# A change to a kernel

A Trainium2 kernel in raw Bass. Each change is traced through the code before it is run; then its result is given, and at the end why.

## The inputs

From the reference program:

~~~python
D_MODEL = 1024
BATCH = 1
SEQ = 256
DEPTH = 1
HEAD_DIM = 64
N_HEADS_A = D_MODEL // (2 * HEAD_DIM)
N_HEADS_B = D_MODEL // (2 * HEAD_DIM)
WIDTH_A = N_HEADS_A * HEAD_DIM
WIDTH_B = N_HEADS_B * HEAD_DIM
MIX_WIDTH = WIDTH_A + WIDTH_B
N_IDX_HEADS = 8
IDX_DIM = 64
TOPK_MAX = 256
D_FF = 2816
N_BUCKETS = 32
MAX_DISTANCE = 128
SPARSE_BLOCK = 32
SB_BLOCK = 128
N_SUBLAYERS = 3
N_MOD = 3 * N_SUBLAYERS
EPS = 1e-6
IN_SIZES = [WIDTH_A, WIDTH_A, WIDTH_A, N_IDX_HEADS * IDX_DIM, IDX_DIM, N_IDX_HEADS,
            WIDTH_B, WIDTH_B, WIDTH_B]
IN_COLS = sum(IN_SIZES)
IN_SPLITS = list(np.cumsum(IN_SIZES)[:-1])
DEPTH_2 = 2
N_A = DEPTH_2 // 2
N_B = DEPTH_2 - N_A
DIFF_HEADS = 8
DIFF_HEAD_DIM = 64
DIFF_V_DIM = 2 * DIFF_HEAD_DIM
DIFF_QK_WIDTH = DIFF_HEADS * 2 * DIFF_HEAD_DIM
DIFF_V_WIDTH = DIFF_HEADS * DIFF_V_DIM
MLA_HEADS = 8
MLA_NOPE = 128
MLA_ROPE = 64
MLA_V = 128
Q_LORA = 384
KV_LORA = 256
D_FF_2 = 4 * D_MODEL
ROPE_THETA = 10000.0
SUBLN_EPS = 1e-5
def setup_inputs(seed=0):
    out = dict(first_inputs(seed))
    for name, value in second_inputs(seed + 1).items():
        if name != "x":
            out[name + "_2"] = value
    return out
def setup_inputs(seed=0):
    import zlib
    import numpy as np
    out = dict(_drawn_inputs(seed))
    spreads = {}
    factors = {'g_out_b': 3.159,
     'attn_norm_g_2': 3.169,
     'lambda_q2_2': 8.0,
     'lambda_k2_2': 6.884,
     'subln_g_2': 4.569,
     'kv_in_norm_g_2': 8.0,
     'kv_norm_g_2': 8.0,
     'q_norm_g_2': 8.0,
     'mlp_norm_g_2': 2.743,
     'final_norm_g_2': 7.879,
     'lambda_q1_2': 6.194,
     'lambda_k1_2': 3.055}
    for name, (base, spread) in spreads.items():
        noise = np.random.default_rng([zlib.crc32(name.encode()), seed]).standard_normal(out[name].shape)
        drawn = base * np.exp(spread * noise) if base else spread * noise
        out[name] = __import__('jax').numpy.asarray(drawn.astype(out[name].dtype))
    for name, factor in factors.items():
        out[name] = (out[name] * factor).astype(out[name].dtype)
    return out
~~~

## The kernel

This version passes the check below. Parts that the changes do not touch are left out, as marked.

~~~python
from contextlib import ExitStack
import numpy as np
import concourse.bass as bass
from concourse import mybir
P = 128
D = 1024
T = 256
UW = 1024
CW = 2 * UW
NR = 5
NS = 5
NEG = -float(2 ** 100)
# ... lines 13 to 84 left out
    def do(self, op, *after):
        self.wait(*after)
        self.count += 1
        op(self.engine).then_inc(self.sem, 1)
        return self.sem, self.count
# ... lines 90 to 100 left out
        self.ap, self.free = ap, []
class Rooms:
    def __init__(self, items):
        self.items = list(items)
    def take(self):
        return self.items.pop(0)
    def give(self, room, *after):
        room.free = list(after)
        self.items.append(room)
class Side:
    def __init__(self, width):
        self.width, self.waiting, self.active, self.patient = width, [], [], []
    def add(self, part, when=lambda: True, last=False):
        self.waiting.append((part, when))
        if last:
            self.patient.append(part)
    def step(self):
        def advance(parts):
            for part in parts:
                if next(part, self) is self:
# ... lines 121 to 123 left out
        for _ in range(2):
            if len(self.active) < self.width and self.waiting and self.waiting[0][1]():
                self.active.append(self.waiting.pop(0)[0])
# ... lines 127 to 131 left out
def build(nc, stream, x, c_row, cols, const, g_post, rel, lam, final_g, out):
    plan = stream_plan()
    with ExitStack() as ctx:
        def sb(name, shape, dt=F32, stack=None):
            return (stack or ctx).enter_context(nc.sbuf_tensor(name, shape, dt))
        def sem(name):
            return ctx.enter_context(nc.semaphore(name))
        raw = sb("raw", [P, NR, CW])
        whi = sb("whi", [P, NS, UW], F32R)
        wlo = sb("wlo", [P, NS, UW], F32R)
        h = sb("h", [P, 2, D])
        tmp = sb("tmp", [P, 2, D])
        nhi = sb("nhi", [P, 8, T], F32R)
        nlo = sb("nlo", [P, 8, T], F32R)
        mhi = sb("mhi", [P, 3, T], F32R)
        mlo = sb("mlo", [P, 3, T], F32R)
        sg = sb("sg", [P, 2, T])
        hm = sb("hm", [P, 2, T])
        hhi = sb("hhi", [P, 2, T], F32R)
        hlo = sb("hlo", [P, 2, T], F32R)
        cst = sb("cst", [P, NCONST])
        identr = sb("identr", [P, P], F32R)
        causalr = sb("causalr", [P, P], F32R)
        strictr = sb("strictr", [P, P], F32R)
        selr = sb("selr", [P, 2, T], F32R)
        cl = sb("cl", [P, NCOLS])
        mod = sb("mod", [P, 48])
# ... lines 159 to 165 stand in the diff
        gates = sb("gates", [P, 2, D], stack=early)
        psum = [ctx.enter_context(nc.psum_tensor(f"ps{b}", [P, 512], F32)) for b in range(4, 8)]
        pacc = ctx.enter_context(nc.psum_tensor("pacc", [P, 4, 512], F32))
        scratch = nc.dram_tensor("bias_rows", [8, 384], F32).ap()
        pe = Lane(nc.tensor, sem("s_pe"))
        act = Lane(nc.scalar, sem("s_act"))
        dve = Lane(nc.vector, sem("s_dve"))
        pool = Lane(nc.gpsimd, sem("s_pool"))
        sp = Lane(nc.sync, None)
        s_raw = [sem(f"s_raw{k}") for k in range(NR)]
        banks = Rooms([Room(p[:, :]) for p in psum])
# ... lines 177 to 182 left out
        def const_of(name, rows=P):
            a, b = CONST[name]
            return cst[0:rows, a:b]
# ... lines 186 to 192 left out
        ident, ones = const_of("ident"), const_of("ones")
# ... lines 194 to 205 left out
        t_c = act.load(silu_c[:, :], bass.AP(tensor=c_row.tensor, offset=c_row.offset, ap=[[0, P], [1, D]]), s_cr, 16)
# ... lines 207 to 213 left out
        def ada_unit(m, src, arrived):
            k = ada["n"][m]
            ada["n"][m] += 1
            t = dve.do(lambda e: e.scalar_tensor_tensor(src, src, 1.0, silu_c[:, :], ALU.mult, ALU.mult,
# ... lines 218 to 255 left out
        def products(outs, after, signal=True):
# ... lines 257 to 269 left out
        def put(o, lt, rh, start=False, stop=False, *after):
            pe.quiet(lambda e: e.matmul(o, lt, rh, start=start, stop=stop), *after)
        def put_last(o, lt, rh, start=False, *after):
            return pe.do(lambda e: e.matmul(o, lt, rh, start=start, stop=True), *after)
        def busy(n):
            b = banks.take()
            for k in range(n):
                tk = put_last(b.ap[:, 0:P], identr[:, :], identr[:, :], True, b.free)
            banks.give(b, tk)
# ... lines 279 to 285 left out
        def block_T(o, unit, tiles, parts, after):
            pairs = [(unit.part(t * P, (t + 1) * P), parts.rows(k), parts.t[k]) for k, t in enumerate(tiles)]
# ... lines 288 to 298 left out
        def rows_times(names, chunks, parts, beside=None, held_back=False):
            done = [None, None]
            for n, (name, k) in enumerate(zip(names, chunks)):
                while k not in parts.t:
                    side.step()
                if held_back and n == len(names) - 2:
                    while chunks[-1] not in parts.t:
                        side.step()
                    hold.append(n)
# ... lines 308 to 321 left out
                feed()
            return done
        t_idr = act.do(lambda e: e.activation(identr[:, :], ident, ACT.Copy), t_const)
# ... lines 325 to 334 stand in the diff
            t = dve.do(lambda e: e.tensor_scalar(v, ssq, 1.0 / n, eps, ALU.mult, ALU.add), *after)
            return r, power(r, v, t)
        def normed(src, dst, n, eps, *after):
# ... lines 338 to 340 left out
            return dve.do(lambda e: e.tensor_scalar(dst, src, r, None, ALU.mult), t)
        dg_free = {0: [], 1: []}
        def diagonal(i, r, *after):
            return dve.do(lambda e: e.tensor_scalar(dg[:, i, :], ident, r, None, ALU.mult), *after, dg_free[i])
        def turn(src, chunks, after, by=None):
            held = [banks.take() for _ in range(chunks)]
# ... lines 347 to 358 left out
        def part_scaled(held, outs, *after):
            last = {}
            for step in range(len(held) + len(outs) - 1):
                for n, (parts, scale) in enumerate(outs):
                    c = step - n
                    if 0 <= c < len(held):
                        b, tk = held[c]
                        chunk_parts(parts, c, b, last.get(c, tk), scale(c), *after, give=n == len(outs) - 1)
                        last[c] = parts.t[c][1]
        def chunk_parts(parts, k, b, tk, s=None, *after, give=True):
            hi, lo, o = parts.hi[:, k, :], parts.lo[:, k, :], b.ap[:, 0:T]
            if s is None:
                t1 = act.do(lambda e: e.activation(hi, o, ACT.Copy), tk, *after)
                t2 = dve.do(lambda e: e.tensor_tensor(lo, o, hi.bitcast(F32), ALU.subtract), t1, *after)
            else:
                t1 = act.do(lambda e: e.activation(hi, o, ACT.Copy, scale=s), tk, *after)
                t2 = dve.do(lambda e: e.scalar_tensor_tensor(lo, o, s, hi.bitcast(F32), ALU.mult, ALU.subtract),
                            t1, *after)
            if give:
                banks.give(b, t2)
            parts.t[k] = [t1, t2]
        def part_shifted(held, parts, scale, shift, *after):
            late = None
            for c, source in enumerate(held):
                chunk = shifted_chunk(c, source, parts, scale(c), shift(c), *after)
                next(chunk)
                next(chunk)
                if late is not None:
# ... lines 387 to 389 left out
        def shifted_chunk(c, source, parts, scale, shift, *after, by_act=False):
# ... lines 391 to 393 left out
            t = act.do(lambda e: e.activation(z, o, ACT.Identity, bias=shift, scale=scale), tk, *after)
# ... lines 395 to 444 left out
        def residual(done, slot=None, t_gate=None, norm=True, table=None):
# ... lines 446 to 449 left out
            def squares(i):
                sums[i] = q = new_stat(2)
                for f in range(2):
                    t1[i] = act.do(lambda e: e.activation(tmp[:, i, half[f]], fix[2 * i + f].ap, ACT.Square,
                                                          scale=D ** -0.5, accum_out=q[:, f:f + 1]), done[i][f])
# ... lines 455 to 542 left out
        def feed_forward(name, blocks, gated, parts, extra=None):
            prev, following = None, None
            hp = Parts(hhi, hlo)
            for j in range(blocks + 1):
# ... lines 547 to 575 left out
                if prev is not None:
# ... lines 577 to 579 left out
                    for i in range(2):
# ... lines 581 to 585 left out
                        done.append([products([o], after) for o in outs])
# ... lines 587 to 590 left out
                if extra is not None:
# ... lines 592 to 596 left out
        for i in range(2):
            ssq = new_stat()
            t = act.do(lambda e: e.activation(tmp[:, i, :], h[:, i, :], ACT.Square, accum_out=ssq), t_x)
            r, t = rstd(ssq, D, EPS, t)
            ts.append([diagonal(i, r, t, t_const)])
        zs = []
        open_fix()
        for c, (b, tk) in enumerate(turn(h, 8, ts, True)):
            z = wk[:, 0:6, :].rearrange("p a b -> p (a b)")[:, c * T:(c + 1) * T]
            t = act.do(lambda e: e.activation(z, b.ap[:, 0:T], ACT.Copy), tk)
            banks.give(b, t)
            zs.append((z, t, None))
        close_fix()
        late = None
        for k in range(8):
# ... lines 612 to 617 left out
            if late is not None:
# ... lines 619 to 635 left out
        def modulations(now=False):
            if todo and (todo[0][0], 7) in ada["done"]:
                seen.append(0)
                if now or len(seen) > 2:
                    seen.clear()
                    todo.pop(0)[1]()
# ... lines 642 to 648 stand in the diff
            gate_load(0)
            gate_load(1)
            for _ in range(4):
                yield
            for lane in (pe, dve, pool):
                lane.wait(t_late)
            t_cau = act.do(lambda e: e.activation(causalr[:, :], const_of("causal"), ACT.Copy), t_late)
            t_str = act.do(lambda e: e.activation(strictr[:, :], const_of("strict"), ACT.Copy), t_late)
# ... lines 657 to 659 left out
            b = banks.take()
            tk = put_last(b.ap[0:8, 0:384], wk[0:32, 7, 0:8], const_of("bucket", 32), True, t_rel, b.free)
            t = act.do(lambda e: e.activation(wk[0:8, 6, :], b.ap[0:8, 0:384], ACT.Copy), tk)
            banks.give(b, t)
            t = act.load(scratch, wk[0:8, 6, :], s_sc, 16, t)
            yield
            t_staged = act.load(staged.rearrange("p (h s) -> p h s", h=8), bass.AP(
# ... lines 667 to 669 left out
            for n in range(4):
                b = banks.take()
                tk = put_last(b.ap, const_of("flip"), staged[:, n * 512:(n + 1) * 512], True, t_staged, b.free)
                t = act.do(lambda e: e.activation(table[:, n * 512:(n + 1) * 512], b.ap, ACT.Copy), tk)
                banks.give(b, t)
                got["table"] = t
# ... lines 676 to 681 left out
        while todo[0][0] <= 4:
            modulations(True)
        ts = residual(done, 0, got["g0"], table=with_ln)
        to_parts_shifted(ts, n1, lambda c: sc[1][:, c:c + 1], lambda c: sh[1][:, c:c + 1], got["sh1"], got["sc1"],
# ... lines 686 to 700 stand in the diff
        def transpose_p(p, t_p, by=None):
            b = banks.take()
            for n in range(3):
                o, a = b.ap[:, n * P:(n + 1) * P], p.ap[:, n * P:(n + 1) * P]
                if by is None:
# ... lines 706 to 708 left out
            rooms.give(p, tk)
            pt = rooms.take()
            t = act.do(lambda e: e.activation(pt.ap, b.ap[:, 0:3 * P], ACT.Copy), tk, pt.free)
            banks.give(b, t)
            return pt, t
        def times_v(pt, v, width, *after):
            b = banks.take()
            o = b.ap
            put(o[:, 0:width], pt.ap[:, 0:P], v[0], True, True, *after, b.free)
            put(o[:, width:2 * width], pt.ap[:, P:2 * P], v[0], True, False)
            tk = put_last(o[:, width:2 * width], pt.ap[:, 2 * P:3 * P], v[1])
            rooms.give(pt, tk)
            return b, tk
        def softmax_exp(src, dst, t_src):
# ... lines 723 to 728 left out
            for i in range(2):
                a, w = widths(i)
                toks.append(act.do(lambda e: e.activation(dst.ap[:, a:a + w], src[:, a:a + w], ACT.Exp,
                                                          bias=mx[:, i:i + 1], accum_out=sm[:, i:i + 1]), t, dst.free))
            return sm, toks
        def scaled_out(b, tk, rs, t_rs, width, at):
            for i in range(2):
                t = dve.do(lambda e: e.tensor_scalar(tmp[:, i, at:at + width], b.ap[:, width * i:width * (i + 1)],
                                                     rs[:, i:i + 1], None, ALU.mult), tk, t_rs)
            banks.give(b, t)
            return t
        wi = new_stat(16)
        score = hm
        t_sel = []
        t_a, t_b = [], []
# ... lines 744 to 752 stand in the diff
                for i in range(2):
                    a, w = widths(i)
                    o = score[:, i, 0:w]
                    base = const_of("topk")[:, i * T:i * T + w] if hh == 0 else o
                    t_s[i] = dve.do(lambda e: e.scalar_tensor_tensor(
                        o, rl.ap[:, a:a + w], wi[:, 8 * i + hh:8 * i + hh + 1], base, ALU.mult, ALU.add),
                        t, t_s[i], t_wi[i])
                rooms.give(rl, *t_s)
                if hh % 2:
# ... lines 762 to 768 left out
                yield
            for i in range(2):
                w = P * (i + 1)
# ... lines 772 to 783 stand in the diff
            tab = table.rearrange("p (h s) -> p h s", h=8)
            for i in range(2):
                a, w = widths(i)
                t = dve.do(lambda e: e.tensor_tensor(lg.ap[:, a:a + w], b.ap[:, a:a + w], tab[:, hh, T - w:T],
                                                     ALU.add), tk, lg.free, got["table"])
            banks.give(b, t)
# ... lines 790 to 792 left out
            yield
            pt, t = transpose_p(lg, t_e)
            yield
# ... lines 796 to 807 stand in the diff
            t = act.do(lambda e: e.activation(lg.ap, lg.ap, ACT.Exp, scale=-1.0), t)
            t = act.do(lambda e: e.activation(lg.ap, lg.ap, ACT.Ln, bias=1.0), t)
            t = dve.do(lambda e: e.scalar_tensor_tensor(lg.ap, z, 0.0, lg.ap, ALU.max, ALU.add), t)
            yield
            yield
            b2 = banks.take()
            put(b2.ap[:, 0:T], tri, lg.ap[:, 0:T], True, False, t, b2.free)
            put(b2.ap[:, P:T], ones, lg.ap[:, T:3 * P], False, True)
            tk = put_last(b2.ap[:, T:3 * P], tri, lg.ap[:, T:3 * P], True)
            t = act.do(lambda e: e.activation(lg.ap, z, ACT.Copy), tk)
            banks.give(b, t)
            t = dve.do(lambda e: e.tensor_tensor(lg.ap, lg.ap, b2.ap[:, 0:3 * P], ALU.subtract), t)
            banks.give(b2, t)
# ... lines 821 to 823 left out
            b, tk = times_v(lg, [vb[:, i, 64 * hh:64 * hh + 64] for i in range(2)], 64, t, t_vb)
            t = act.do(lambda e: e.activation(tmp[:, :, 512 + 64 * hh:576 + 64 * hh],
                                              b.ap[:, 0:P].rearrange("p (i w) -> p i w", i=2), ACT.Copy), tk)
            banks.give(b, t)
            t_b.append(t)
        def copied(a, b, n, *after):
            if n % 2:
                return act.do(lambda e: e.activation(a, b, ACT.Copy), *after)
# ... lines 832 to 834 left out
        for i in range(2):
            t1 = copied(va[:, i, :], fix[2 * i].ap, 1, done[i])
            t2 = copied(vb[:, i, :], fix[2 * i + 1].ap, 0, done[i])
            fix[2 * i].free, fix[2 * i + 1].free = [t1], [t2]
            t_va.append(t1)
            t_vb.append(t2)
# ... lines 841 to 843 left out
        for i in range(2):
            b = banks.take()
            pairs = [(n1.tokens(k, i), u.part(k * 72, k * 72 + 72), []) for k in range(8)]
            tk = products([(b.ap[:, 0:72], pairs, True, True)], [*u.ready, *b.free])
            t = dve.do(lambda e: e.tensor_scalar(wi[:, 8 * i:8 * i + 8], b.ap[:, 64:72], 512.0 ** -0.5, None,
                                                 ALU.mult), tk)
            t_wi.append(t)
            t = normed(b.ap[:, 0:64], tmp[:, i, 0:64], 64, EPS, t)
            banks.give(b, t)
            t_kn.append(dve.do(lambda e: e.tensor_copy(tmp[:, i, 64:128], tmp[:, i, 0:64]), t))
        u.release(tk)
        feed()
        def keys_of_index():
            b = banks.take()
            for i in range(2):
                tk = pe.do(lambda e: e.transpose(b.ap[:, i * P:(i + 1) * P], tmp[:, i, 0:P], ident), t_kn[i], b.free)
            t = act.do(lambda e: e.activation(kiT, b.ap[:, 0:T], ACT.Copy, scale=col("kidx_g")), tk)
            banks.give(b, t)
            return t
        side.add(index_part(), lambda: 8 in t_q, last=True)
        for hh in range(8):
            side.add(stick_head(hh), lambda hh=hh: 16 + hh // 2 in t_q)
        for hh in range(8):
            side.add(sparse_head(hh), lambda hh=hh: 4 + hh // 2 in t_q and len(t_sel) == 2)
# ... lines 868 to 873 left out
        def half_norms(a, t_in, free):
            return [half_norm(i, a, t_in, arena[:, free + 512 * i:free + 512 * i + 512]) for i in range(2)]
        half_b = None
        order = [8, 9, 10, 11] + [g + j for j in range(4) for g in (12, 16)] + [g + j for j in range(4) for g in (0, 4)]
        for n, j in enumerate(order):
            b = banks.take()
# ... lines 880 to 891 stand in the diff
            side.step()
# ... lines 893 to 906 stand in the diff
                b = banks.take()
                for i in range(2):
                    tk = pe.do(lambda e: e.matmul(b.ap[:, i * P:(i + 1) * P], tmp[:, i, a + c * P:a + (c + 1) * P],
# ... lines 910 to 913 left out
                t1 = act.do(lambda e: e.activation(hi, o, ACT.Copy, scale=s), tk)
                t2 = dve.do(lambda e: e.scalar_tensor_tensor(lo, o, s, hi.bitcast(F32), ALU.mult, ALU.subtract), t1)
                o1.t[k] = [t1, t2]
                banks.give(b, t2)
        mixed(512, 4, half_b)
        units_done = [0]
        def during_out():
            units_done[0] += 1
            side.step()
# ... lines 923 to 929 stand in the diff
        done = rows_times([("out", k) for k in OUT_ORDER], OUT_ORDER, o1, during_out, held_back=True)
        ts = residual(done, 1, got["g1"], table=with_silu)
        to_parts_shifted(ts, n1, lambda c: sc[0][:, c:c + 1], lambda c: sh[0][:, c:c + 1], got["sh2"], got["sc2"])
# ... lines 933 to 936 left out
        ts = residual(done, 0, got["g2"], table=with_ln)
        early.close()
        n2 = Parts(sb("n2hi", [P, 8, T], F32R), sb("n2lo", [P, 8, T], F32R))
        g8 = mod[:, 32:33]
        t_g8 = dve.do(lambda e: e.tensor_scalar(g8, col("subln_g"), 1.0 - LAMBDA0, None, ALU.mult))
        to_parts(ts, [(n1, lambda c: col("attn_g", c))], first=True)
        cos, sin, rotm = const_of("cos"), const_of("sin"), const_of("rot")
        xs = Rooms([Room(sg[:, n, :]) for n in range(2)])
        ys = Rooms([Room(hm[:, n, :]) for n in range(2)])
        def roped(o, b, tk, s):
            xb, yb = xs.take(), ys.take()
            t = act.do(lambda e: e.activation(xb.ap, b.ap[:, 0:T], ACT.Copy, scale=s), tk, xb.free)
# ... lines 949 to 972 stand in the diff
            for f in range(2):
                t = copied(vd[:, i, f * 512:f * 512 + 512], fix[2 * i + f].ap, f, done[i])
                fix[2 * i + f].free = [t]
                t_v.append(t)
        open_fix()
        t_q = {}
        t_a = []
# ... lines 980 to 990 stand in the diff
                banks.give(b, *t_e)
                parts.append((ex, sm, t_e))
            (x0, s0, t0), (x1, s1, t1) = parts
            r0, r1 = new_stat(2), new_stat(2)
            t0 = dve.do(lambda e: e.reciprocal(r0, s0), t0)
            t1 = dve.do(lambda e: e.reciprocal(r1, s1), t1)
            t1 = dve.do(lambda e: e.tensor_scalar(r1, r1, nl, None, ALU.mult), t1, t_nl)
            ts = []
            for i in range(2):
                a, w = widths(i)
                t = dve.do(lambda e: e.tensor_scalar(x0.ap[:, a:a + w], x0.ap[:, a:a + w], r0[:, i:i + 1], None,
                                                     ALU.mult), t0)
                ts.append(dve.do(lambda e: e.scalar_tensor_tensor(x0.ap[:, a:a + w], x1.ap[:, a:a + w], r1[:, i:i + 1],
                                                                  x0.ap[:, a:a + w], ALU.mult, ALU.add), t, t1))
            rooms.give(x1, *ts)
# ... lines 1006 to 1009 left out
            b, tk = times_v(pt, [vd[:, i, P * hh:P * hh + P] for i in range(2)], P, t, t_v)
            ov, ds, ssq = rooms.take(), rooms.take(), new_stat(2)
            for i in range(2):
                to = (ov, ds)[i]
                t = act.do(lambda e: e.activation(to.ap[:, 2 * P:3 * P], b.ap[:, i * P:i * P + P], ACT.Square,
                                                  accum_out=ssq[:, i:i + 1]), tk, to.free)
            r, t = rstd(ssq, P, 1e-5, t)
            t_ov = dve.do(lambda e: e.tensor_copy(ov.ap[:, 0:T], b.ap[:, 0:T]), t, ov.free)
            banks.give(b, t_ov)
            for i in range(2):
                t = dve.do(lambda e: e.tensor_scalar(ds.ap[:, i * P:i * P + P], ident, r[:, i:i + 1], None, ALU.mult),
                           t, ds.free)
            yield
            b = banks.take()
# ... lines 1024 to 1026 left out
            rooms.give(ov, tk)
            rooms.give(ds, tk)
            chunk_parts(n2, hh, b, tk, g8, t_g8)
        side = Side(5)
        for hh in range(8):
            side.add(diff_head(hh), lambda hh=hh: 8 + hh in t_q)
        pend = None
        for hh in range(8):
            for g in (0, 8):
                b = banks.take()
# ... lines 1037 to 1043 stand in the diff
                pend = (g + hh, rope)
                feed()
                side.step()
        t_q[pend[0]] = next(pend[1])
# ... lines 1048 to 1068 left out
        def low_norm(done, accs, width, at):
            ts = []
            for i in range(2):
                t = normed(accs[i].ap[:, 0:width], tmp[:, i, at:at + width], width, EPS, done[i])
                accs[i].free = [t]
                ts.append([t])
            return ts
        done_kv = low("dkv", 2, n1, 4, T, fix[0:2])
        done_q = low("dq", 4, n2, 2, 384, fix[2:4])
        t_ckv = low_norm(done_kv, fix[0:2], T, 0)
        b = banks.take()
# ... lines 1080 to 1087 stand in the diff
        ckv, cq = Parts(hhi, hlo), Parts(mhi, mlo)
        part_scaled(turn(tmp[:, :, 0:T], 2, t_ckv), [(ckv, lambda c: col("kv_g", c))])
        t_kr = next(rope)
        t_cq = low_norm(done_q, fix[2:4], 384, 512)
        t_kn = []
        for f in range(2):
            u = Unit(("ukn", f))
            for g in range(4):
                b = banks.take()
                tk = block_T(b.ap[:, 0:T], u, (2 * g, 2 * g + 1), ckv, b.free)
                n = 4 * f + g
                t = copied(kn[:, n, :], b.ap[:, 0:T], n, tk)
                banks.give(b, t)
                t_kn.append(t)
            u.release(tk)
            feed()
        part_scaled(turn(tmp[:, :, 512:896], 3, t_cq), [(cq, lambda c: col("q_g", c))])
        done = rows_times([("ukv", k) for k in range(2)], range(2), ckv)
        t_v = []
        for i in range(2):
            for f in range(2):
                t = copied(vm[:, i, f * 512:f * 512 + 512], fix[2 * i + f].ap, f, done[i])
                fix[2 * i + f].free = [t]
                t_v.append(t)
        open_fix()
# ... lines 1113 to 1125 stand in the diff
            banks.give(b, *t_e)
            rs, ds = new_stat(2), rooms.take()
            t = dve.do(lambda e: e.reciprocal(rs, sm), t_e)
            by = [ds.ap[:, i * P:i * P + P] for i in range(2)]
            for i in range(2):
                t = dve.do(lambda e: e.tensor_scalar(by[i], ident, rs[:, i:i + 1], None, ALU.mult), t, ds.free)
            yield
            yield
            pt, t = transpose_p(ex, [*t_e, t], by)
            rooms.give(ds, pe.last())
            yield
            b = banks.take()
            v = [vm[:, i, P * hh:P * hh + P] for i in range(2)]
            put(b.ap[:, 0:T], v[0], pt.ap[:, 0:T], True, False, t, t_v, b.free)
            tk = put_last(b.ap[:, P:T], v[1], pt.ap[:, T:3 * P])
            rooms.give(pt, tk)
            chunk_parts(o2, hh, b, tk)
        o2 = Parts(nhi, nlo)
        side = Side(5)
        for hh in range(8):
            side.add(latent_head(hh), lambda hh=hh: hh in t_qn and hh // 2 in t_qr)
        units, pend = [], None
        for n, blk in enumerate(UQ_ORDER):
            b = banks.take()
            for k in range(3):
                m = 3 * n + k
                if m % 8 == 0:
                    units.append(Unit(("uq", m // 8)))
# ... lines 1154 to 1160 left out
            if blk < 8:
                t_qn[blk] = t = (act.do(lambda e: e.activation(qn[:, blk, :], b.ap[:, 0:T], ACT.Copy, scale=scale), tk)
                                 if blk % 2 else
                                 dve.do(lambda e: e.tensor_scalar(qn[:, blk, :], b.ap[:, 0:T], scale, None, ALU.mult), tk))
                banks.give(b, t)
                if pend is not None:
# ... lines 1167 to 1173 stand in the diff
        while any(b not in banks.items for b in fix):
            side.step()
        close_fix()
        done = rows_times([("o_b", k) for k in range(8)], range(8), o2, side.step, held_back=True)
        s_fg = sem("s_fg")
        fg = arena[:, 8448:9472]
        t_fg = sp.load(fg, bass.AP(tensor=final_g.tensor, offset=final_g.offset, ap=[[0, P], [1, D]]), s_fg, 16)
# ... lines 1181 to 1185 left out
        for i in range(2):
            for f in range(2):
                w = slice(f * 512, f * 512 + 512)
                t = dve.do(lambda e: e.scalar_tensor_tensor(tmp[:, i, w], h[:, i, w], rs[i], fg[:, w], ALU.mult,
                                                            ALU.mult), t_rs[i], t_fg)
# ... lines 1191 to 1194 left out
def constants():
    c = np.zeros((P, NCONST), np.float32)
    def put(name, a):
        s, e = CONST[name]
        c[:a.shape[0], s:e] = a
    i = np.arange(P)
    put("ident", np.eye(P))
# ... lines 1202 to 1207 left out
    put("rot", r)
    put("flip", np.eye(P)[::-1])
    put("tri", (i[:, None] >= i[None, :]).astype(np.float32))
    put("ones", np.ones((P, P)))
    put("causal", np.where(i[None, :] > i[:, None], NEG, 0.0))
    put("strict", np.where(i[:, None] >= i[None, :], NEG, 0.0))
    inv = (np.float32(10000.0) ** (-np.arange(0, 64, 2, dtype=np.float32) / np.float32(64))).astype(np.float32)
    ang = (np.arange(T, dtype=np.float32)[:, None] * inv[None, :]).astype(np.float32)
    put("cos", np.cos(ang).astype(np.float32).T[i % 32])
    put("sin", np.sin(ang).astype(np.float32).T[i % 32])
    t = np.arange(T)
    m = np.where(t[None, :] > t[:, None], MASKED, 0.0)
    put("topk", m.reshape(2, P, T).transpose(1, 0, 2).reshape(P, 2 * T))
# ... lines 1221 to 1225 left out
    put("bucket", ((bucket[None, :] == np.arange(32)[:, None]) & (dist[None, :] >= 0)).astype(np.float32))
    return c
def tiles_T(w):
    k, m = w.shape
    return w.reshape(k // P, P, m // P, P).transpose(2, 1, 0, 3).reshape(m // P, P, k)
def lay_out(v):
# ... lines 1232 to 1235 left out
    for f in range(2):
# ... lines 1237 to 1240 left out
        src[f"mlp{f}_down"] = v["w_down_2"][f].reshape(-1, P, D)
# ... lines 1242 to 1244 left out
    src["in_v"] = np.concatenate([w[:, 1024:1536], w[:, 3144:3656]], axis=1).reshape(8, P, D)
    src["in_i"] = w[:, 2048:2120].reshape(8, P, 72).transpose(1, 0, 2).reshape(1, P, 576)
    src["out"] = v["w_out"][0].reshape(8, P, D)
    w = v["w_qkv_a_2"][0]
    src["qk"] = tiles_T(w[:, 0:2048])
    src["v"] = w[:, 2048:3072].reshape(8, P, D)
    src["o_a"] = v["w_o_a_2"][0].reshape(8, P, D)
# ... lines 1252 to 1263 left out
    src["o_b"] = v["w_o_b_2"][0].reshape(8, P, D)
    seen = {}
    for n, (kind, j) in enumerate(plan):
# ... lines 1267 to 1270 left out
        elif kind != "pad":
            a = src[kind][j]
            stream[n, :, :a.shape[1]] = a
    stream = np.ascontiguousarray(stream.reshape(-1, 2, P, UW).transpose(0, 2, 1, 3)).reshape(-1, P, CW)
    cols = np.zeros((P, NCOLS), np.float32)
    def put(name, a):
        a = np.asarray(a).reshape(-1, P).T
        cols[:, COLS[name]:COLS[name] + a.shape[1]] = a
    put("g_pre", v["g_pre"])
    put("b_ada", v["b_ada"])
    put("attn_g", v["attn_norm_g_2"])
    put("kv_in_g", v["kv_in_norm_g_2"])
    put("mlp_g", v["mlp_norm_g_2"])
    put("subln_g", v["subln_g_2"])
    put("kv_g", v["kv_norm_g_2"])
    put("q_g", v["q_norm_g_2"])
    put("out_g", np.concatenate([v["g_out_a"][0], v["g_out_b"][0]]))
    put("kidx_g", np.concatenate([v["g_kidx"][0], v["g_kidx"][0]]))
    return {
        "stream": stream,
        "x": np.ascontiguousarray(v["x"][0]),
        "c_row": np.ascontiguousarray(v["c"]).reshape(1, D),
# ... lines 1293 to 1296 left out
        "lam": np.concatenate([v["lambda_q1_2"], v["lambda_k1_2"], v["lambda_q2_2"], v["lambda_k2_2"]]).reshape(1, 256),
        "final_g": np.ascontiguousarray(v["final_norm_g_2"]).reshape(1, D),
    }
# ... lines 1300 to 1306 stand in the diff
        arrays[f"in_{name}"] = a
        args.append(nc.dram_tensor(f"in_{name}", a.shape, F32, kind="ExternalInput").ap())
    args.append(nc.dram_tensor("out_0", (T, D), F32, kind="ExternalOutput").ap())
    build(nc, *args)
    r = run_bass_kernel_spmd(nc, [arrays], core_ids=[0])
    return np.asarray(r.results[0]["out_0"]).reshape(1, T, D)
~~~

## The check

Each version is built for the chip and then run in the instruction-level simulator with its race detector on. The run must end, and the outputs must be finite and agree with the reference within bounds. A version can fail by a data race, a semaphore race, a deadlock, NaN or inf, wrong values, a read of memory that it has not written, or a refusal by the build. The simulator fills memory that was never written with NaN and refuses most reads of bytes that still belong to an earlier tile.

## Change 1, to the kernel above

~~~diff
--- before.py
+++ after.py
@@ -159,7 +159,7 @@
         st = sb("st", [P, 480])
         wk = sb("wk", [P, 8, 384])
         dg = sb("dg", [P, 2, P])
-        arena = sb("arena", [P, 9472])
+        arena = sb("arena", [P, 12544])
         adac = sb("adac", [P, 72])
         early = ctx.enter_context(ExitStack())
         silu_c = sb("silu_c", [P, D], stack=early)
@@ -325,10 +325,15 @@
         pe.wait(t_const, t_idr)
         half = mod[:, 39:40]
         t_half = pool.do(lambda e: e.memset(half, -0.5))
+        padded = arena[:, 0:6144].rearrange("p (n r) -> p n r", n=24)
+        lohi = (slice(0, 64), slice(64, 128))
+        t_zero = t_half
+        for c in range(2):
+            t_zero = pool.do(lambda e: e.memset(padded[lohi[1 - c], c:24:2, :], 0.0), t_zero)
         def power(r, v, t):
             w = v.shape[-1]
             ex = half if w == 1 else half.to_broadcast([P, w])
-            return pool.do(lambda e: e.tensor_tensor(r, v, ex, ALU.pow), t, t_half)
+            return pool.do(lambda e: e.tensor_tensor(r, v, ex, ALU.pow), t, t_zero)
         def rstd(ssq, n, eps, *after):
             w = ssq.shape[-1]
             v, r = new_stat(w), new_stat(w)
@@ -642,7 +647,7 @@
                     if not now:
                         feed()
         s_sc, s_tab = sem("s_sc"), sem("s_tab")
-        staged, table = arena[:, 2048:4096], arena[:, 7424:9472]
+        staged, table = arena[:, 6144:8192], arena[:, 10496:12544]
         def constants_and_table():
             t_late = act.load(cst[:, NEARLY:NCONST], const[:, NEARLY:NCONST], s_late, 16)
             t_rel = act.load(wk[0:32, 7, 0:8], rel, s_rel, 16)
@@ -686,15 +691,23 @@
                          first=True)
         def view(a, n, rest):
             return arena[:, a:a + n * rest].rearrange("p (n r) -> p n r", n=n)
-        lohi = (slice(0, 64), slice(64, 128))
         rooms = Rooms([Room(wk[:, n, :]) for n in range(8)])
         for r_ in rooms.items:
             r_.free = n1.t[7]
         side = Side(5)
-        qkT = view(0, 20, T)
-        qaT, kaT, qiT, qbT, kbT = (qkT[:, 4 * g:4 * g + 4, :] for g in range(5))
-        va, vb = view(5120, 2, 512), view(6144, 2, 512)
-        kiT = arena[:, 7168:7424]
+        qaT, qiT, kbT = (padded[:, 8 * g:8 * g + 8, :] for g in range(3))
+        kaT, qbT = view(6144, 4, T), view(7168, 4, T)
+        va, vb = view(8192, 2, 512), view(9216, 2, 512)
+        kiT = arena[:, 10240:10496]
+        def halved(o, b, s, after, turn=0):
+            out = []
+            for c in range(2):
+                to, of = o[lohi[c], c, :], b[lohi[c], :]
+                if (c + turn) % 2:
+                    out.append(dve.do(lambda e: e.tensor_scalar(to, of, s, None, ALU.mult), after, t_zero))
+                else:
+                    out.append(act.do(lambda e: e.activation(to, of, ACT.Copy, scale=s), after, t_zero))
+            return out
         t_q = {}
         def widths(i):
             return P * i, P * (i + 1)
@@ -744,9 +757,9 @@
         def index_part():
             t_s = [None, None]
             for hh in range(8):
-                b, q = banks.take(), lohi[hh % 2]
-                put(b.ap[:, 0:P], qiT[q, hh // 2, 0:P], kiT[q, 0:P], True, True, t_q[8 + hh // 2], t_ki, b.free)
-                tk = put_last(b.ap[:, P:3 * P], qiT[q, hh // 2, P:T], kiT[q, :], True)
+                b = banks.take()
+                put(b.ap[:, 0:P], qiT[:, hh, 0:P], kiT[:, 0:P], True, True, t_q[8 + hh // 2], t_ki, b.free)
+                tk = put_last(b.ap[:, P:3 * P], qiT[:, hh, P:T], kiT, True)
                 rl = rooms.take()
                 t = act.do(lambda e: e.activation(rl.ap, b.ap[:, 0:3 * P], ACT.Relu), tk, rl.free)
                 banks.give(b, t)
@@ -772,12 +785,12 @@
                 t_sel.append(dve.do(lambda e: e.tensor_scalar(selr[:, i, 0:w], score[:, i, 0:w], BETWEEN, NEG,
                                                               ALU.is_ge, ALU.mult), t_s[i]))
         def sparse_head(hh):
-            q, blk = lohi[hh % 2], hh // 2
+            blk = hh // 2
             b = banks.take()
             for i in range(2):
                 a, w = widths(i)
                 o = b.ap[:, a:a + w]
-                put(o, qaT[q, blk, P * i:P * i + P], kaT[q, blk, 0:w], True, False, t_q[blk], t_q[4 + blk], b.free)
+                put(o, qaT[:, hh, P * i:P * i + P], kaT[:, blk, 0:w], True, False, t_q[blk], t_q[4 + blk], b.free)
                 put(o, identr[:, :], selr[:, i, 0:w], False, False, t_sel)
                 tk = put_last(o[:, w - P:w], identr[:, :], causalr[:, :])
             lg = rooms.take()
@@ -796,12 +809,12 @@
             b, tk = times_v(pt, [va[:, i, 64 * hh:64 * hh + 64] for i in range(2)], 64, t, t_va)
             t_a.append(scaled_out(b, tk, rs, t_rs, 64, 64 * hh))
         def stick_head(hh):
-            q, blk, tri = lohi[hh % 2], hh // 2, const_of("tri")
+            blk, tri = hh // 2, const_of("tri")
             b = banks.take()
             z = b.ap[:, 0:3 * P]
-            put(z[:, 0:T], kbT[q, blk, 0:P], qbT[q, blk, :], True, False, t_q[12 + blk], t_q[16 + blk], b.free)
+            put(z[:, 0:T], kbT[:, hh, 0:P], qbT[:, blk, :], True, False, t_q[12 + blk], t_q[16 + blk], b.free)
             put(z[:, 0:P], identr[:, :], strictr[:, :], False, True)
-            put(z[:, T:3 * P], kbT[q, blk, P:T], qbT[q, blk, P:T], True, False)
+            put(z[:, T:3 * P], kbT[:, hh, P:T], qbT[:, blk, P:T], True, False)
             tk = put_last(z[:, T:3 * P], identr[:, :], strictr[:, :])
             lg = rooms.take()
             t = act.do(lambda e: e.activation(lg.ap, z, ACT.Abs), tk, lg.free)
@@ -880,12 +893,18 @@
             u = Unit(("in_t", j))
             tk = block_T(b.ap[:, 0:T], u, range(8), n1, b.free)
             u.release(tk)
-            s = 0.125 if j // 4 in (0, 3) else 1.0
-            if n % 2 or n < 12:
-                t = act.do(lambda e: e.activation(qkT[:, j, :], b.ap[:, 0:T], ACT.Copy, scale=s), tk)
+            g, m, o = j // 4, j % 4, b.ap[:, 0:T]
+            if g == 0:
+                t = halved(qaT[:, 2 * m:2 * m + 2, :], o, 0.125, tk)
+            elif g == 1:
+                t = [act.do(lambda e: e.activation(kaT[:, m, :], o, ACT.Copy), tk)]
+            elif g == 2:
+                t = halved(qiT[:, 2 * m:2 * m + 2, :], o, 1.0, tk)
+            elif g == 3:
+                t = [act.do(lambda e: e.activation(qbT[:, m, :], o, ACT.Copy, scale=0.125), tk)]
             else:
-                t = dve.do(lambda e: e.tensor_scalar(qkT[:, j, :], b.ap[:, 0:T], s, None, ALU.mult), tk)
-            banks.give(b, t)
+                t = halved(kbT[:, 2 * m:2 * m + 2, :], o, 1.0, tk)
+            banks.give(b, *t)
             if n == 0:
                 t_ki = keys_of_index()
             feed()
@@ -893,14 +912,14 @@
             t_q[j] = t
             modulations()
             if len(t_b) == 8 and len(t_sel) == 2 and half_b is None:
-                half_b = half_norms(512, t_b, 2048)
+                half_b = half_norms(512, t_b, 4096)
         while len(t_b) < 8 or len(t_sel) < 2:
             side.step()
         while any(b not in banks.items for b in fix):
             side.step()
         close_fix()
         if half_b is None:
-            half_b = half_norms(512, t_b, 2048)
+            half_b = half_norms(512, t_b, 4096)
         o1 = Parts(nhi, nlo)
         def mixed(a, chunk, ts):
             for c in range(4):
@@ -923,7 +942,7 @@
             modulations(units_done[0] == 5)
             if units_done[0] == 3:
                 side.finish()
-                norms.append(half_norms(0, t_a, 0))
+                norms.append(half_norms(0, t_a, 5120))
             elif units_done[0] == 4:
                 mixed(0, 0, norms[0])
         norms = []
@@ -949,24 +968,29 @@
             t0 = pool.do(lambda e: e.tensor_tensor(yb.ap, xb.ap, cos, ALU.mult), t, yb.free)
             yield
             tk = put_last(b.ap[:, T:2 * T], rotm, xb.ap, True, t)
-            t = dve.do(lambda e: e.tensor_tensor(o, b.ap[:, T:2 * T], sin, ALU.mult), tk)
+            turned = o if o.shape[1] == T else xb.ap
+            t = dve.do(lambda e: e.tensor_tensor(turned, b.ap[:, T:2 * T], sin, ALU.mult), tk)
             banks.give(b, t)
-            t = dve.do(lambda e: e.tensor_tensor(o, o, yb.ap, ALU.add), t, t0)
-            xs.give(xb, t)
-            ys.give(yb, t)
+            if turned is o:
+                t = [dve.do(lambda e: e.tensor_tensor(o, o, yb.ap, ALU.add), t, t0)]
+            else:
+                t = [dve.do(lambda e: e.tensor_tensor(o[q, c, :], xb.ap[q, :], yb.ap[q, :], ALU.add), t, t0)
+                     for c, q in enumerate(lohi)]
+            xs.give(xb, *t)
+            ys.give(yb, *t)
             yield t
         s_lam = sem("s_lam")
-        lrow = arena[:, 8448:8704]
+        lrow = arena[:, 10240:10496]
         t_l = sp.load(lrow, bass.AP(tensor=lam.tensor, offset=lam.offset, ap=[[0, P], [1, 256]]), s_lam, 16,
                       pe.last(), act.last(), dve.last())
-        l4, lp = lrow.rearrange("p (a d) -> p a d", a=4), arena[:, 8704:8832].rearrange("p (a d) -> p a d", a=2)
+        l4, lp = lrow.rearrange("p (a d) -> p a d", a=4), arena[:, 10496:10624].rearrange("p (a d) -> p a d", a=2)
         t = dve.do(lambda e: e.tensor_tensor(lp, l4[:, 0:4:2, :], l4[:, 1:4:2, :], ALU.mult), t_l)
         ls, le, nl = new_stat(2), new_stat(2), new_stat(1)
         t = dve.do(lambda e: e.tensor_reduce(ls, lp, AX_X, ALU.add), t)
         t = act.do(lambda e: e.activation(le, ls, ACT.Exp), t)
         t = dve.do(lambda e: e.tensor_tensor(nl, le[:, 1:2], le[:, 0:1], ALU.subtract), t)
         t_nl = dve.do(lambda e: e.tensor_scalar(nl, nl, LAMBDA0, None, ALU.subtract), t)
-        qT, kT, vd = view(0, 8, T), view(2048, 8, T), view(4096, 2, D)
+        qT, kT, vd = padded[:, 0:16, :], view(6144, 8, T), view(8192, 2, D)
         done = rows_times([("v", k) for k in range(8)], range(8), n1)
         t_v = []
         for i in range(2):
@@ -980,11 +1004,12 @@
         def diff_head(hh):
             parts = []
             for c in range(2):
-                b, q = banks.take(), lohi[c]
+                b = banks.take()
                 for i in range(2):
                     a, w = widths(i)
                     o = b.ap[:, a:a + w]
-                    put(o, qT[q, hh, P * i:P * i + P], kT[q, hh, 0:w], True, False, t_q[hh], t_q[8 + hh], b.free)
+                    put(o, qT[:, 2 * hh + c, P * i:P * i + P], kT[:, hh, 0:w], True, False, t_q[hh], t_q[8 + hh],
+                        b.free)
                     tk = put_last(o[:, w - P:w], identr[:, :], causalr[:, :])
                 ex = rooms.take()
                 sm, t_e = softmax_exp(b.ap, ex, tk)
@@ -1037,7 +1062,7 @@
                 u = Unit(("qk", g + hh))
                 tk = block_T(b.ap[:, 0:T], u, range(8), n1, b.free)
                 u.release(tk)
-                rope = roped((kT if g else qT)[:, hh, :], b, tk, 1.0 if g else 0.125)
+                rope = roped(kT[:, hh, :] if g else qT[:, 2 * hh:2 * hh + 2, :], b, tk, 1.0 if g else 0.125)
                 next(rope)
                 if pend is not None:
                     t_q[pend[0]] = next(pend[1])
@@ -1080,8 +1105,8 @@
         u = Unit(("dkr", 0))
         tk = block_T(b.ap[:, 0:T], u, range(8), n1, b.free)
         u.release(tk)
-        qn, kn, vm, qr = view(0, 8, T), view(2048, 8, T), view(4096, 2, D), view(6144, 4, T)
-        kr = arena[:, 7168:7424]
+        qn, kn, vm, qr = view(6144, 8, T), view(2048, 8, T), view(4096, 2, D), padded[:, 0:8, :]
+        kr = arena[:, 8192:8448]
         rope = roped(kr, b, tk, 1.0)
         next(rope)
         feed()
@@ -1113,13 +1138,12 @@
         scale = 192.0 ** -0.5
         t_qn, t_qr, t_a = {}, {}, []
         def latent_head(hh):
-            q = lohi[hh % 2]
             b = banks.take()
             for i in range(2):
                 a, w = widths(i)
                 o = b.ap[:, a:a + w]
                 put(o, qn[:, hh, P * i:P * i + P], kn[:, hh, 0:w], True, False, t_qn[hh], t_kn[hh], b.free)
-                put(o, qr[q, hh // 2, P * i:P * i + P], kr[q, 0:w], False, False, t_qr[hh // 2], t_kr)
+                put(o, qr[:, hh, P * i:P * i + P], kr[:, 0:w], False, False, t_qr[hh // 2], t_kr)
                 tk = put_last(o[:, w - P:w], identr[:, :], causalr[:, :])
             ex = rooms.take()
             sm, t_e = softmax_exp(b.ap, ex, tk)
@@ -1167,7 +1191,7 @@
                     t_qr[pend[0]] = next(pend[1])
                     pend = None
             else:
-                rope = roped(qr[:, blk - 8, :], b, tk, scale)
+                rope = roped(qr[:, 2 * (blk - 8):2 * (blk - 8) + 2, :], b, tk, scale)
                 next(rope)
                 pend = (blk - 8, rope)
             side.step()
@@ -1300,7 +1324,7 @@
 def kernel(**inputs):
     import concourse.bacc as bacc
     from concourse.bass_utils import run_bass_kernel_spmd
-    nc = bacc.Bacc("TRN2", target_bir_lowering=False, num_devices=1)
+    nc = bacc.Bacc("TRN2", target_bir_lowering=False, num_devices=1, dynamic_dma_scratch_size=1024)
     laid = lay_out({k: np.asarray(a) for k, a in inputs.items()})
     arrays, args = {}, []
     for name, a in laid.items():
~~~

### Trace

1. Hunks in order.
 - `arena` grows from 9472 to 12544 fp32 columns.
 - New `padded` (arena 0:6144, 24 blocks of 256), two Pool memsets, `t_zero`; `power` waits `t_zero`.
 - `staged` moves to 6144:8192, `table` to 10496:12544.
 - `qaT`, `qiT`, `kbT` become padded blocks 0-7, 8-15, 16-23; `kaT` 6144, `qbT` 7168, `va` 8192, `vb` 9216, `kiT` 10240; new `halved`.
 - `index_part`, `sparse_head`, `stick_head` contract 128 partitions instead of 64.
 - The projection loop dispatches by group; `half_norms` scratch moves to 4096 and 5120.
 - `roped` gains a path through `turned = xb.ap`; `lrow`, `lp`, `qT`, `kT`, `vd` move.
 - `diff_head`, `qk` loop, `qn`, `qr`, `kr`, `latent_head` and the uq loop follow.
 - `dynamic_dma_scratch_size=1024`.

2. Space, in bytes per partition.
 - raw 40960, whi and wlo 40960, h and tmp 16384, nhi and nlo 16384, mhi and mlo 6144, sg/hm/hhi/hlo 8192.
 - identr/causalr/strictr 1536, selr 2048, mod 192, st 1920, wk 12288, dg 1024, arena 50176, adac 288. Running sum: 198496.
 - The constants visible by name come to about 2304 columns, 9216 bytes, and cl to about 600, giving about 208300.
 - The early pair (silu_c, gates) adds 12288; after `early.close()` n2 adds 16384 instead, so the peak is about 224700.
 - The Trainium skill gives 229376 active bytes with a 16 KiB descriptor scratch. With the scratch at 1024 the limit would be 228352, and about 3.6 KiB remains. NCONST and NCOLS are left out, so this is an estimate. With the old scratch it would not fit, so the scratch argument belongs to the growth. The visible loads are on `act` and `sp`, which do not write software descriptor rings.

3. Zeros. For c=0 the memset covers partitions 64:128 of even blocks; for c=1 partitions 0:64 of odd blocks. `halved` for m=0 writes partitions 0:64 of block 0 and 64:128 of block 1, the complement. Head hh=5 reads block 5 with `kaT[:, 2, :]`: the odd half of block 5 is data, the even half is zero, matching the old `lohi[1]`. PE waits `t_q[blk]`, whose writers waited `t_zero`. A list as token is accepted elsewhere (`b.free`, `t_sel`), so the list in `t_q` closes.

4. `halved` has ScalarE and VectorE reading one PSUM bank with no mutual order. Is that a bank collision? The halves are partitions 0:64 and 64:128, thus disjoint quadrants. The Trainium skill says that different quadrants of one bank may be accessed at once. By that rule it closes; a checker that works by whole bank would object, and that is not shown.

5. Scratch over zeros. `half_norms(512, t_b, 4096)` uses 4096:5120, blocks 16-19 of `kbT`, after all eight stick heads have given tokens. `half_norms(0, t_a, 5120)` uses 5120:6144. Later `qT` is blocks 0-15 (0:4096), so its zeros survive, and `qr` is blocks 0-7, whose zero halves are not written by `qT` either. This closes.

6. Moved regions.
 - `lrow` 10240:10496 falls on `kiT`; the load waits `pe.last(), act.last(), dve.last()`.
 - `lp` falls on `table`, which VectorE itself read earlier and whose last tick the load waited.
 - `kT` over `kaT`/`qbT`, `vd` over `va`/`vb`, `kn` over upper `qT`, `qn` over `kT`, `kr` over `vd`: each write waits a PE product issued after the last PE read of the old contents. The Trainium skill states that MATMULs complete in program order, so these close.
 - `fg` 8448:9472 now lies in `vd`, and its load names no wait. The stream loads before it on SP appear to depend on ring slots freed long after the diff heads; those lines are left out, so nothing is rested on it.

7. `roped`, first trip: hh=0, g=0. `o = qT[:, 0:2, :]` has shape [P, 2, 256], so `o.shape[1]` is 2, not T, and `turned` is `xb.ap` = `sg[:, 0, :]`. First `next`: ScalarE writes xb (token t), then Pool runs `tensor_tensor(yb.ap, xb.ap, cos, ALU.mult)` after t, giving t0. So Pool reads xb. The second `next` runs `put_last(..., rotm, xb.ap, True, t)`, PE waiting t only, giving tk. VectorE then runs `tensor_tensor(turned, b.ap[:, T:2 * T], sin, ALU.mult)` with the single wait `tk`.

8. Is the VectorE write of xb ordered after the Pool read? PE's read is covered by tk. Pool's read ends at t0, and t0 is first waited by the following ADD, after xb has been overwritten. The chain act t → PE tk → VectorE never passes through Pool. In the old code this instruction wrote `o`, a buffer Pool does not read, so the wait on t0 at the ADD was enough.

9. Might something else make VectorE wait for Pool past t0 in between? Between the two `next` calls come `feed()`, `side.step()`, the next `block_T`, and the next rope's first half. On the first trip `t_q` is empty, so no diff head is active and no `rstd` runs there. The next rope's act copy takes the second sg room and touches no t0. `feed` is left out; even if it used Pool, VectorE would have to wait on a Pool tick later than t0, and no printed line does so.

10. Middle and last trips. For hh=4, a diff head's `rstd` may make VectorE wait on a later `power` tick, covering some trips by chance. In the uq loop, `latent_head` uses `reciprocal` and no `power`. The previous rope's ADD waits its own t0, not the current one. With `qr[:, 2 * (blk - 8):...]` the same unguarded overwrite of `sg` recurs. For `kT` and `kr`, `shape[1]` is T and the old path stands.

11. Operand legality in the new path: the final ADDs read `xb.ap[q, :]` and `yb.ap[q, :]` on the same partitions as the output, both in SBUF with equal start quadrants. The write of `turned` has one PSUM input and one SBUF input. These are legal.

12. Weighing: layout, zeros and moved buffers close; space fits if the scratch argument acts as named. The standing fault is Pool reading `xb.ap` while VectorE may overwrite it, ordered by nothing printed, four or more times across qk and uq. The forecast is a data race reported on `sg`, first at the first query head of the second attention.

Verdict before the run: it fails with a data race (chance of passing: 7 in 100).

### Result

The version failed with a data race.

~~~text
RaceCondition: Single-core race (core 0)
WRITE(sg) without proper synchronization with prior op READ(sg) which is Pool instruction #36, but this WRITE is only synchronized with Pool instructions through #35.
Prior Instruction I-7625 :  PL TensorTensor wait:S[s_act]>=474 out=[dt.float32@hm_set:[[512, 128], [1, 256]]] in=[dt.float32@sg_set:[[512, 128], [1, 256]], dt.float32@cst_set+896:[[2304, 128], [1, 256]]] op=AluOpType.mult  update:S[s_pool]++1
Current Instruction I-7665 : DVE TensorTensor wait:S[s_pe]>=714 out=[dt.float32@sg_set:[[512, 128], [1, 256]]] in=[dt.float32@ps7_set+256:[[512, 128], [1, 256]], dt.float32@cst_set+1152:[[2304, 128], [1, 256]]] op=AluOpType.mult  update:S[s_dve]++1
~~~

## Trying a fix

Step 8 found it: I-7625 is the Pool multiply t0, instruction #36, reading `xb.ap` in `sg`; I-7665 is the VectorE write of `turned`, waiting only s_pe>=714 and ordered through Pool #35. The shared helper `roped` must make that write wait for t0.

~~~diff
--- before.py
+++ after.py
@@ -970,5 +970,5 @@
             tk = put_last(b.ap[:, T:2 * T], rotm, xb.ap, True, t)
             turned = o if o.shape[1] == T else xb.ap
-            t = dve.do(lambda e: e.tensor_tensor(turned, b.ap[:, T:2 * T], sin, ALU.mult), tk)
+            t = dve.do(lambda e: e.tensor_tensor(turned, b.ap[:, T:2 * T], sin, ALU.mult), tk, t0)
             banks.give(b, t)
             if turned is o:
~~~

With `tk, t0` both readers of `xb.ap`, PE and Pool, finish before the overwrite, at every query head in the qk and uq loops. Pool's multiply needs only earlier tokens, so no waiting cycle arises, and no buffer grows. What remains is a fault hidden behind the first stop: `kr` and `fg` over `vd`, or `qr` over `qT`. Traced orders look sound, though the order before `fg` rests on left-out lines, so passing is likely. Chance of passing: 87 in 100.

The patched version passed the check.

The run confirms that the wait on `t0` ends the race and that no second fault lay behind it in the simulator; the patched version was not run on a chip. The wait cures the query rows but adds more order than needed: for `kT` and `kr` the sine product goes into `o`, which Pool does not read, so its overlap with Pool's cosine product is given up. All the calls share `roped`, and no other printed place needs mending.

## Why change 1 failed

A write must be ordered after each reader of the old bytes; a wait on one reader covers another only if that reader is itself ordered after the other. The rule comes from the message and the code, and the Trainium skill's overview agrees that engines run independently and that unsynchronized access to one memory is a real hazard. Before the change the product went into `o`, so waiting `t0` at the ADD was enough. A chip is exposed too: a late Pool read would take sine products in place of the query (not run).

The trace in hindsight. The forecast was right. Step 8 decided it, and step 7 derived the branch from the shape. Step 12's "first at the first query head" is likely but not confirmed: the message names no head. Steps 2 and 9 lean on left-out lines (NCONST, NCOLS, `feed`) and say so. The message prints a row step of 2304 for `cst`, and its steps count elements (the 512 printed for `sg` is that tensor's 2 × 256 columns), so it confirms step 2's "about 2304 columns, 9216 bytes". The patched version, which passed, settles for the checker the doubts about space, the two engines on one bank in step 4, and `fg` in step 6.

To carry over. When a change sends a result into a buffer that was only an input, list every engine that reads that buffer and check that the new write is ordered after each read of the old bytes, not just after the read that feeds it.
